# A change to a kernel

A Trainium2 kernel in raw Bass. Each change is traced through the code before it is run; then its result is given, and at the end why.

## The inputs

From the reference program:

~~~python
D_MODEL = 2048
BATCH = 1
SEQ = 256
DEPTH = 1
DEC_BATCH = 8
DEC_SEQ = 4
PAST_LEN = 2048
PAGE_SIZE = 128
N_MIXERS = 4
D_MIX = D_MODEL
D_GROUP = D_MIX // N_MIXERS
N_SUB = 4
D_SUB = D_GROUP // N_SUB
N_PROJ = 8
CONV_A_W = 31
POOL_WINDOWS = (2, 4, 8, 16)
POOL_BUF = max(POOL_WINDOWS) - 1
SCONV_W = 3
CHUNK = 128
D_FF = int(math.ceil(D_MODEL * 8 / 3 / 256) * 256)
EPS = 1e-6
kernel_name = "hybrid_conv_pool_sconv_sgu_decoder_step"
_drawn_inputs = setup_inputs
def setup_inputs(seed: int = 0) -> dict:
    key = jax.random.key(seed)
    ks = jax.random.split(key, 32)
    f32 = jnp.float32
    nrm = lambda k, shape, s: jax.random.normal(k, shape, f32) * s
    return {
        "x_prompt": nrm(ks[0], (BATCH, SEQ, D_MODEL), 1.0),
        "x_sample": nrm(ks[1], (DEC_BATCH, DEC_SEQ, D_MODEL), 1.0),
        "state_conv_a": nrm(ks[2], (DEPTH, DEC_BATCH, CONV_A_W - 1, D_GROUP), 0.5),
        "state_pool": nrm(ks[3], (DEPTH, DEC_BATCH, POOL_BUF, D_GROUP), 1.0),
        "state_sconv": nrm(ks[4], (DEPTH, DEC_BATCH, SCONV_W - 1, D_GROUP), 0.5),
        "norm_mix_g": 1.0 + nrm(ks[5], (DEPTH, D_MODEL), 0.05),
        "w_in": nrm(ks[6], (DEPTH, D_MODEL, N_PROJ * D_GROUP), D_MODEL ** -0.5),
        "conv_a_w": nrm(ks[7], (DEPTH, CONV_A_W, D_GROUP), CONV_A_W ** -0.5),
        "conv_a_b": nrm(ks[8], (DEPTH, D_GROUP), 0.02),
        "ln_a_g": 1.0 + nrm(ks[9], (DEPTH, D_GROUP), 0.05),
        "ln_a_b": nrm(ks[10], (DEPTH, D_GROUP), 0.02),
        "pool_w": nrm(ks[11], (DEPTH, N_SUB, D_SUB, D_SUB), D_SUB ** -0.5),
        "pool_scale": 1.0 + nrm(ks[12], (DEPTH, D_GROUP), 0.1),
        "sconv_w": nrm(ks[13], (DEPTH, SCONV_W, D_GROUP), SCONV_W ** -0.5),
        "sgu_ln_g": 1.0 + nrm(ks[14], (DEPTH, D_GROUP), 0.05),
        "sgu_ln_b": nrm(ks[15], (DEPTH, D_GROUP), 0.02),
        "sgu_w": nrm(ks[16], (DEPTH, N_SUB, CHUNK, CHUNK), CHUNK ** -0.5),
        "sgu_b": 1.0 + nrm(ks[17], (DEPTH, N_SUB, CHUNK), 0.05),
        "out_norm_g": 1.0 + nrm(ks[18], (DEPTH, D_MIX), 0.05),
        "w_out": nrm(ks[19], (DEPTH, D_MIX, D_MODEL), D_MIX ** -0.5),
        "norm_ffn_g": 1.0 + nrm(ks[20], (DEPTH, D_MODEL), 0.05),
        "w_gate": nrm(ks[21], (DEPTH, D_MODEL, D_FF), D_MODEL ** -0.5),
        "w_up": nrm(ks[22], (DEPTH, D_MODEL, D_FF), D_MODEL ** -0.5),
        "w_down": nrm(ks[23], (DEPTH, D_FF, D_MODEL), D_FF ** -0.5),
        "final_norm_g": 1.0 + nrm(ks[24], (D_MODEL,), 0.05),
    }
def setup_inputs(seed=0):
    import zlib
    import numpy as np
    out = dict(_drawn_inputs(seed))
    spreads = {}
    factors = {'conv_a_b': 3.422, 'ln_a_b': 7.105, 'sgu_ln_b': 2.856, 'sgu_b': 4.098}
    for name, (base, spread) in spreads.items():
        noise = np.random.default_rng([zlib.crc32(name.encode()), seed]).standard_normal(out[name].shape)
        drawn = base * np.exp(spread * noise) if base else spread * noise
        out[name] = __import__('jax').numpy.asarray(drawn.astype(out[name].dtype))
    for name, factor in factors.items():
        out[name] = (out[name] * factor).astype(out[name].dtype)
    return out
~~~

## The kernel

This version passes the check below. Parts that the changes do not touch are left out, as marked.

~~~python
from contextlib import ExitStack
import concourse.bass as bass
from concourse import mybir
from concourse.alu_op_type import AluOpType as ALU
ACT = mybir.ActivationFunctionType
F32 = mybir.dt.float32
F32R = mybir.dt.float32r
P = 128
D = 2048
KD = D // P
SEQ = 256
NB, NS = 8, 4
T = SEQ + NB * NS
GRP = 512
NG = GRP // P
F = 5632
NF = F // GRP
CW = 31
PW = 15
SW = 3
EPS = 1e-6
TK = 2
TILE = TK * GRP
RING = 4
BANKS = 6
XQ = 8
AHEAD = RING - 1
HALF_TILES, EARLY = 2, 6
# ... lines 29 to 45 left out
T_LOOP = T_U0 + PER
PER_DN = GRP // (TK * P)
BODY = 2 * PER + (D // GRP) * PER_DN
T_END = T_LOOP + (NF - 1) * BODY
TILES = T_END + (D // GRP) * PER_DN
# ... lines 51 to 53 left out
S_LOOP = S_U0 + 1
S_BODY = 2 + D // GRP
S_END = S_LOOP + (NF - 1) * S_BODY
# ... lines 57 to 81 left out
HT = T // 2
PIECES = [(0, slice(0, 4)), (0, slice(4, 8)), (0, slice(8, 12)), (0, slice(12, 16)),
# ... lines 84 to 94 left out
def use_of(strip, n):
    return NG * strip + n
def hybrid_step(nc, a, o):
    ctx = ExitStack()
    with ctx:
        def sb(name, cols, dt=F32):
            return ctx.enter_context(nc.sbuf_tensor(name, [P, cols], dt))
        def sem(name):
            return ctx.enter_context(nc.semaphore(name))
        def blocks(t, n=NG):
            return t.rearrange("p (n t) -> p n t", n=n)
# ... lines 106 to 110 left out
        wh, wl = sb("wh", RING * TILE, F32R), sb("wl", RING * TILE, F32R)
        X = blocks(x_sb, KD)
        XH, XL = blocks(xh_sb[:, :], KD), blocks(xl_sb[:, :], KD)
        MH, ML = blocks(mh_sb[:, :], KD), blocks(ml_sb[:, :], KD)
        NT = NG * T
# ... lines 116 to 118 left out
        T4, SQ = blocks(t4_sq[:, 0:NT]), blocks(t4_sq[:, NT:2 * NT])
# ... lines 120 to 135 left out
        sum_sq, one_sq = vt_sb[:, 0:T], vt_sb[:, T:2 * T]
        stat_h, stat_l = sb("stat_h", T, F32R), sb("stat_l", T, F32R)
        LOW, HIGH = slice(0, P // 2), slice(P // 2, P)
        ident, ones_d = (sb(n, P) for n in ("ident", "ones_d"))
# ... lines 140 to 149 left out
        WT = blocks(wt[:, :])
        PWV, BROW, INV = blocks(pw[:, :]), blocks(brow[:, 0:NG * P]), blocks(inv[:, :])
        def v(name, b):
            return vec[:, VROW[name] + b:VROW[name] + b + 1]
# ... lines 154 to 177 left out
        def squares_of(q):
            return (T1, T2, T4, SQ)[q // 2][:, q % 2 * TK:q % 2 * TK + TK, :]
        def last_square(b):
            return (T0, HU, SG, SQ)[b // NG][:, b % NG, :]
        GAINED = blocks(work[:, NT:4 * NT], 3 * NG)
        def gained(bs):
            return T0[:, bs.start - 3 * NG:bs.stop - 3 * NG, :] if bs.start >= 3 * NG else GAINED[:, bs, :]
        Y = x_sb.rearrange("p (h b t) -> p h b t", h=2, b=KD)
        TOKENS = [slice(h * HT, h * HT + HT) for h in range(2)]
        bank = [ctx.enter_context(nc.psum_tensor(f"bank{i}", [P, 512], F32)) for i in range(BANKS + 2)]
        raw_landed = [sem(f"raw_landed{i}") for i in range(RING)]
        x_landed = [sem(f"x_landed{i}") for i in range(XQ)]
        sgu_landed, mats_landed, hist_landed = (sem(n) for n in ("sgu_landed", "mats_landed", "hist_landed"))
        leading_hi = sem("leading_hi")
        first_landed = [sem(f"first_landed{t}") for t in range(HALF_TILES)]
        first_hi, first_lo, x0_landed = sem("first_hi"), sem("first_lo"), sem("x0_landed")
        hi_ready, lo_ready, tile_used = sem("hi_ready"), sem("lo_ready"), sem("tile_used")
        banks_full, banks_free = sem("banks_full"), sem("banks_free")
        misc_full, b_out, vt_ready = sem("misc_full"), sem("b_out"), sem("vt_ready")
        x_hi, x_lo, y_hi, y_lo = sem("x_hi"), sem("x_lo"), sem("y_hi"), sem("y_lo")
        const_ready, pads_ready, masked, zs_ready = (sem(n) for n in (
            "const_ready", "pads_ready", "masked", "zs_ready"))
        inv_filled, sums, pool_chain, dve_chain, act_chain = (sem(n) for n in ("inv_filled", "sums", "pool_chain", "dve_chain", "act_chain"))
        root_made, root_ready, var_used = sem("root_made"), sem("root_ready"), sem("var_used")
        gate_scaled, gate_sig, gate_ready, glu_ready, conv_done = (sem(n) for n in (
            "gate_scaled", "gate_sig", "gate_ready", "glu_ready", "conv_done"))
        pin_ready, cin_ready, pool_level, pooled = (sem(n) for n in ("pin_ready", "cin_ready", "pool_level", "pooled"))
        d_cent, d_unit, vn_ready, d_out = sem("d_cent"), sem("d_unit"), sem("vn_ready"), sem("d_out")
        a_cent, a_unit, a_act, a_out = sem("a_cent"), sem("a_unit"), sem("a_act"), sem("a_out")
        squares, x_squares, halved, quartered = sem("squares"), sem("x_squares"), sem("halved"), sem("quartered")
        stat_hi, stat_lo, lifted, summed = (sem(n) for n in ("stat_hi", "stat_lo", "lifted", "summed"))
        short_done, c_scaled, sums_dve = sem("short_done"), sem("c_scaled"), sem("sums_dve")
        pw_hi, pw_lo, pooled_hi, pooled_lo = sem("pw_hi"), sem("pw_lo"), sem("pooled_hi"), sem("pooled_lo")
        scaled = [sem(f"scaled{m}") for m in range(4)]
        mix_hi, mix_lo = [sem(f"mix_hi{m}") for m in range(4)], [sem(f"mix_lo{m}") for m in range(4)]
        conv_s_prod, conv_s_sum, conv_s_bias = (sem(n) for n in ("conv_s_prod", "conv_s_sum", "conv_s_bias"))
        z_biased, x_added, x2_squares, x2_added = (sem(n) for n in ("z_biased", "x_added", "x2_squares", "x2_added"))
# ... lines 215 to 220 stand in the diff
        def w_rows(w, row, col):
            return w[row:row + TK * P, col:col + GRP].rearrange("(k p) n -> p k n", k=TK)
        def tile_source(t):
            if t < T_OUT:
                s, kt = divmod(t, PER)
                return w_rows(a["w_in"], kt * TK * P, STRIPS[s] * GRP)
            if t < T_G0:
                _, s, m, half = OUT_TILES[t - T_OUT]
                return w_rows(a["w_out"], m * GRP + half * TK * P, s * GRP)
            if t < T_U0:
# ... lines 231 to 233 left out
            s, kt = divmod(t - T_END, PER_DN)
            return w_rows(a["w_down"], (NF - 1) * GRP + kt * TK * P, s * GRP)
        def loop_source(g, j):
            if j < PER or j >= BODY - PER:
                w, kt = (a["w_gate"], j) if j < PER else (a["w_up"], j - (BODY - PER))
                return w[kt * TK * P:(kt + 1) * TK * P, bass.ds(g * GRP + GRP, GRP)].rearrange("(k p) n -> p k n", k=TK)
            s, kt = divmod(j - PER, PER_DN)
            return w_down_rows(g, kt)[:, :, s * GRP:(s + 1) * GRP]
        def w_down_rows(g, kt):
            return a["w_down"][bass.ds(g * GRP + kt * TK * P, TK * P), :].rearrange("(k p) n -> p k n", k=TK)
        def slot(buf, t):
            return buf[:, (t % RING) * TILE:(t % RING + 1) * TILE]
        class Chain:
            def __init__(self, eng, s):
                self.eng, self.s, self.n = eng, s, 0
            def __call__(self, ins):
                self.n += 1
                ins.then_inc(self.s, 1)
                self.eng.wait_ge(self.s, self.n)
        def misc_bank(name):
            return bank[BANKS + MISC_AT[name] % 2]
        block = ctx.enter_context(nc.Block())
        def load_half(queue, t, k, landed):
            half = slot(raw, t)[:, k * GRP:(k + 1) * GRP]
            queue.dma_start(half, tile_source(t)[:, k, :]).then_inc(landed, 16)
        @block.sync
        def _(sp):
            def load(t, src, lo_count, landed_in):
                if lo_count is not None:
                    sp.wait_ge(lo_ready, lo_count)
                sp.dma_start(slot(raw, t).rearrange("p (k n) -> p k n", k=TK), src).then_inc(raw_landed[landed_in], 16)
            sp.dma_start(gx_sb[:, 0:KD + T], a["x"][:, 0:KD + T]).then_inc(x0_landed, 16)
            sp.dma_start(gx_sb[:, KD + T:KD + 2 * T], a["x"][:, KD + T:KD + 2 * T]).then_inc(x_landed[0], 16)
            for t in range(1, T_LOOP):
                if t < XQ:
                    at = slice(KD + t * TK * T, KD + (t + 1) * TK * T)
                    sp.dma_start(gx_sb[:, at], a["x"][:, at]).then_inc(x_landed[t], 16)
                if t >= HALF_TILES:
# ... lines 272 to 286 left out
            for t in range(T_END, TILES):
                load(t, tile_source(t), t - RING + 1, t % RING)
            for i, (h, bs) in enumerate(PIECES):
                sp.wait_ge(y_ready, i + 1)
                sp.dma_start(o["y"][:, h, bs, :], Y[:, h, bs, :]).then_inc(y_stored, 16)
            sp.wait_ge(y_stored, 16 * len(PIECES))
# ... lines 293 to 297 left out
        def _(pool):
            chain = Chain(pool, pool_chain)
            pool.memset(ones_d[:, :], -1.0 / D).then_inc(const_ready, 1)
# ... lines 301 to 304 left out
            pool.memset(mean_d[:, :].bitcast(F32), -1.0 / D).then_inc(const_ready, 1)
            pool.memset(mean_g[:, :].bitcast(F32), -1.0 / GRP).then_inc(const_ready, 1)
# ... lines 307 to 325 left out
            for l in range(1, NS):
                chain(pool.tensor_tensor(LAG[:, :, :, l:NS], V[:, :, :, 0:NS - l], lag_weights(l), ALU.mult))
                chain(pool.tensor_tensor(ZS[:, :, :, l:NS], ZS[:, :, :, l:NS], LAG[:, :, :, l:NS], ALU.add))
            pool.wait_ge(mix_lo[MIX_B], HALVES)
            pool.tensor_tensor(T2[:, :, SEQ:T].rearrange("p g (s r) -> p g s r", s=NB), ZS,
                               BROW[:, :, 0:NS].unsqueeze(2).to_broadcast([P, NG, NB, NS]), ALU.add).then_inc(zs_ready, 1)
            for b in range(1, KD - NG):
                pool.wait_ge(last_sq, b + 1)
                ins = pool.tensor_tensor(sum_sq, last_square(0) if b == 1 else sum_sq, last_square(b), ALU.add)
                if b == KD - NG - 1:
                    ins.then_inc(sums, 1)
                else:
                    chain(ins)
# ... lines 339 to 344 stand in the diff
                    act.wait_ge(tile_used, used)
                act.activation(slot(wh, t), slot(raw, t), ACT.Copy).then_inc(hi_ready, 1)
            def hi_at(t):
                if t < TILES:
                    hi(t, 16 * (t // RING + 1), t - RING + 1 if t >= RING else None)
            def square(src, ready, count, prior=None):
                act.wait_ge(ready, count)
                if prior is not None:
                    act.wait_ge(stat_lo, STATS.index(prior) + 1)
                act.activation(SQ, src, ACT.Square).then_inc(squares, 1)
            def root(name):
                _, r, t = SETS[name in IN_PAIR]
                act.wait_ge(misc_full, MISC_AT[name] + 1)
                act.activation(r, misc_bank(name)[:, 0:T], ACT.Abs_reciprocal_sqrt, bias=eps[:, :]).then_inc(root_made, 1)
                act.wait_ge(root_made, NORM[name] + 1)
                act.activation(t, r, ACT.Square, scale=0.5 ** 0.5).then_inc(root_ready, 1)
            def lift(name):
                act.wait_ge(quartered, STATS.index(name) + 1)
                src = B_SUM if name == "a_mean" else SQ
                act.activation(lifted_sum[LOW, :], src[HIGH, 0, :], ACT.Copy).then_inc(lifted, 1)
            def mixer_hi(m, src):
                for h in range(HALVES):
                    act.wait_ge(scaled[m], h * TK + TK)
                    act.activation(MH[:, m * NG + h * TK:m * NG + h * TK + TK, :], src[:, h * TK:h * TK + TK, :],
                                   ACT.Copy).then_inc(mix_hi[m], 1)
            def table(func):
                act.activation(scrap[:, :], ones_d[:, 0:1], func)
            def x_block(b):
                act.activation(XH[:, b, :], X[:, b, :], ACT.Copy, scale=mix_gain(b)).then_inc(x_hi, 1)
            def x_part(q):
                act.wait_ge(x_landed[q], 16)
                for b in range(q * TK, (q + 1) * TK):
                    x_block(b)
            def hi_half(t, k):
                act.wait_ge(*((first_landed[t], 16) if k == 0 else (raw_landed[t], 16)))
                half = slice(k * GRP, (k + 1) * GRP)
                act.activation(slot(wh, t)[:, half], slot(raw, t)[:, half], ACT.Copy).then_inc(first_hi if k == 0 else hi_ready, 1)
            def hi_first_half():
                act.wait_ge(first_landed[0], 16)
                for cols, made in ((slice(0, GRP // 2), leading_hi), (slice(GRP // 2, GRP), first_hi)):
# ... lines 385 to 393 stand in the diff
            act.wait_ge(x_landed[0], 16)
            x_block(1)
            hi_half(0, 1)
            x_part(1)
            hi_half(1, 0)
            hi_half(1, 1)
            for q in range(HALF_TILES, AHEAD):
                x_part(q)
                hi_at(q)
            for t in range(T_LOOP):
# ... lines 404 to 407 left out
                for q in range(min(2 * t, t + AHEAD), min(2 * t + 2, t + AHEAD + 1, XQ)):
                    act.activation(squares_of(q), X[:, q * TK:q * TK + TK, :], ACT.Square).then_inc(x_squares, 1)
# ... lines 410 to 415 left out
                if t == PER - 1:
                    for n in range(NG):
# ... lines 418 to 421 left out
                        act.activation(T0[:, n, :], bank[use_of(0, n) % BANKS][:, 0:T], ACT.Copy).then_inc(banks_free, 1)
# ... lines 423 to 425 left out
                if t == 13:
                    act.wait_ge(mats_landed, 32)
                    act.activation(PW_H, PWV, ACT.Copy).then_inc(pw_hi, 1)
                if t == 28:
                    for h in range(HALVES):
                        act.wait_ge(pooled, h * TK + TK)
                        act.activation(POOL_H[:, h * TK:h * TK + TK, :], T2[:, h * TK:h * TK + TK, :], ACT.Copy).then_inc(pooled_hi, 1)
                if t == 12:
                    table(ACT.Abs_reciprocal_sqrt)
                if t == 17:
                    act.wait_ge(banks_free, use_of(1, NG - 1) + 1)
# ... lines 437 to 440 left out
                    for b in range(NG):
                        act.activation(T1[:, b, 0:SEQ], G[:, b, 0:SEQ], ACT.Identity, bias=v("conv_a_b", b),
                                       scale=tap(0, b)).then_inc(conv_done, 1)
# ... lines 444 to 447 left out
                if t == 24:
                    act.wait_ge(banks_free, use_of(2, NG - 1) + 1)
                    act.dma_start(o["p"], PP[:, :, SEQ:]).then_inc(b_stored, 16)
                if 30 <= t <= 31:
                    for b in (0, 1) if t == 30 else (2, 3):
                        act.wait_ge(misc_full, MISC_AT[f"b{b}"] + 1)
                        act.activation(T2[:, b, :], misc_bank(f"b{b}")[:, 0:T], ACT.Copy,
                                       scale=v("pool_scale", b)).then_inc(b_out, 1)
# ... lines 456 to 461 left out
                if t == 42:
                    act.wait_ge(d_unit, 1)
                    for b in range(NG):
                        act.activation(T0[:, b, :], T0[:, b, :], ACT.Identity, bias=v("sgu_ln_b", b),
                                       scale=v("sgu_ln_g", b)).then_inc(vn_ready, 1)
                if t == 44:
                    for c in range(2):
                        act.wait_ge(misc_full, MISC_AT[f"vt{c}"] + 1)
                        act.activation(vt[:, c, :], misc_bank(f"vt{c}")[:, :], ACT.Copy).then_inc(vt_ready, 1)
# ... lines 471 to 477 left out
                if t == 56:
                    act.wait_ge(banks_free, use_of(6, NG - 1) + 1)
# ... lines 480 to 490 left out
                if t == 78:
                    act.wait_ge(a_stored, 16)
                    act.wait_ge(a_unit, 1)
                    for b in range(NG):
                        act.activation(SG[:, b, :], T1[:, b, :], ACT.Sigmoid, bias=v("ln_a_b", b),
                                       scale=v("ln_a_g", b))
                        act.activation(T1[:, b, :], T1[:, b, :], ACT.Identity, bias=v("ln_a_b", b),
                                       scale=v("ln_a_g", b)).then_inc(a_act, 1)
# ... lines 499 to 503 left out
                if t in Y_AT:
                    for b in range(Y_AT[t] * NG, Y_AT[t] * NG + NG):
                        act.wait_ge(banks_free, use_of(S_OUT + NG + b // NG, b % NG) + 1)
                        act.activation(XH[:, b, :], X[:, b, :], ACT.Copy, scale=v("norm_ffn_g", b)).then_inc(y_hi, 1)
                    if Y_AT[t] == NG - 1:
                        act.wait_ge(mix_lo[MIX_A], HALVES)
                    act.activation((T2, T4, SQ, T1)[Y_AT[t]], X[:, Y_AT[t] * NG:Y_AT[t] * NG + NG, :],
                                   ACT.Square).then_inc(x2_squares, 1)
                if t == T_U0:
                    for b in range(NG):
                        act.wait_ge(banks_free, use_of(S_G0, b) + 1)
# ... lines 515 to 517 left out
            def hidden_hi(count):
                for b in range(NG):
                    act.wait_ge(banks_free, count + b + 1)
                    act.activation(MH[:, b, :], HU[:, b, :], ACT.Copy).then_inc(h_hi, 1)
            hidden_hi(use_of(S_U0, 0))
            with act.Fori(0, NF - 1) as g:
                for j in range(BODY):
                    t = T_LOOP + j + AHEAD
                    hi(t, g * (16 * BODY // RING) + 16 * (t // RING + 1), g * BODY + (t - RING + 1))
                    if j == PER:
                        for b in range(NG):
                            act.wait_ge(banks_free, g * (S_BODY * NG) + (use_of(S_LOOP, b) + 1))
                            act.activation(T0[:, b, :], SG[:, b, :], ACT.Sigmoid).then_inc(ffn_sig, 1)
                    if j == BODY - 1:
                        hidden_hi(g * (S_BODY * NG) + use_of(S_LOOP + S_BODY - 1, 0))
            def last_squares(bs):
                for b in bs:
                    act.wait_ge(banks_free, use_of(S_END, b) + 1)
                    act.activation(last_square(b), X[:, b, :], ACT.Square).then_inc(last_sq, 1)
            def gain(m):
                for b in range(m * NG, m * NG + NG):
                    act.activation(gained(slice(b, b + 1))[:, 0, :], X[:, b, :], ACT.Copy, scale=v("final_norm_g", b)).then_inc(y_gained, 1)
            table(ACT.Abs_reciprocal_sqrt)
            for t in range(T_END, TILES):
                hi_at(t + AHEAD)
                if t > T_END and (t - T_END) % PER_DN == 0:
# ... lines 544 to 561 stand in the diff
            steps_done = [NG]
            def lo(t, count):
                dve.wait_ge(hi_ready, count)
                dve.tensor_tensor(slot(wl, t), slot(raw, t), slot(wh, t).bitcast(F32), ALU.subtract).then_inc(lo_ready, 1)
            def lo_at(t):
                if t < TILES:
                    lo(t, t + 1)
            def strip_block(strip, n, last_tile):
                if n < NG - 1:
                    dve.wait_ge(banks_full, full_at(strip, n))
                else:
                    dve.wait_ge(tile_used, last_tile + 1)
                return bank[use_of(strip, n) % BANKS]
            def in_block(strip, n):
                return strip_block(strip, n, (strip + 1) * PER - 1)
            def x_block(b):
                dve.wait_ge(x_hi, b + 1)
                dve.scalar_tensor_tensor(out=XL[:, b, :], in0=X[:, b, :], scalar=mix_gain(b),
# ... lines 580 to 583 left out
            def lo_half(t, k):
                dve.wait_ge(*((first_hi, t + 1) if k == 0 else (hi_ready, t + 1)))
                half = slice(k * GRP, (k + 1) * GRP)
                dve.tensor_tensor(slot(wl, t)[:, half], slot(raw, t)[:, half], slot(wh, t)[:, half].bitcast(F32),
                                  ALU.subtract).then_inc(first_lo if k == 0 else lo_ready, 1)
            def inv_root(name, dst, k_set=0):
# ... lines 590 to 592 left out
                dve.scalar_tensor_tensor(out=t, in0=misc_bank(name)[:, 0:T], scalar=-EPS, in1=t, op0=ALU.add,
                                         op1=ALU.mult).then_inc(var_used, 1)
                dve.wait_ge(var_used, k + 1)
                chain(dve.scalar_tensor_tensor(out=dst, in0=t, scalar=1.5, in1=r, op0=ALU.add, op1=ALU.mult))
            def fold(dst, src, i):
                dve.tensor_tensor(dst[:, 0:2, :], src[:, 0:2, :], src[:, 2:4, :], ALU.add).then_inc(halved, 1)
                dve.wait_ge(halved, i)
                dve.tensor_tensor(dst[:, 0, :], dst[:, 0, :], dst[:, 1, :], ALU.add).then_inc(quartered, 1)
                dve.wait_ge(quartered, i)
                if STATS[i - 1] not in ACROSS:
                    if i > 1:
                        dve.wait_ge(misc_full, MISC_AT[STATS[i - 2]] + 1)
                    dve.tensor_copy(stat_h[:, :], dst[:, 0, :]).then_inc(stat_hi, 1)
                    dve.wait_ge(stat_hi, i)
                    dve.tensor_tensor(stat_l[:, :], dst[:, 0, :], stat_h[:, :].bitcast(F32), ALU.subtract).then_inc(stat_lo, 1)
            def fold_across(dst, i):
# ... lines 609 to 611 left out
                dve.tensor_tensor(total, total, lifted_sum[LOW, :], ALU.add).then_inc(summed, 1)
                dve.wait_ge(misc_full, MISC_AT[STATS[i - 2]] + 1)
# ... lines 614 to 621 left out
            def mixer_lo(m, y):
                for h in range(HALVES):
                    bs, ms = slice(h * TK, h * TK + TK), slice(m * NG + h * TK, m * NG + h * TK + TK)
                    dve.wait_ge(mix_hi[m], h + 1)
                    dve.tensor_tensor(ML[:, ms, :], y[:, bs, :], MH[:, ms, :].bitcast(F32), ALU.subtract).then_inc(mix_lo[m], 1)
            def conv_steps(n):
                for i in range(steps_done[0], steps_done[0] + n):
# ... lines 629 to 631 left out
                    dve.scalar_tensor_tensor(out=acc, in0=src, scalar=tap(k, b), in1=acc, op0=ALU.mult,
                                             op1=ALU.add).then_inc(conv_done, 1)
# ... lines 634 to 638 left out
            def sample_sum(b):
                ys = T1[:, b, SEQ:].rearrange("p (s r) -> p s r", s=NB)
                dve.wait_ge(conv_s_prod, b + 1)
                dve.tensor_reduce(out=ys, in_=WINDOWS[b % 2], axis=mybir.AxisListType.X, op=ALU.add).then_inc(conv_s_sum, 1)
# ... lines 643 to 649 left out
            def pool_sums(dst, src, width):
                start = 2 * width - 1
                dve.tensor_tensor(dst[:, :, start:PL], src[:, :, start:PL], src[:, :, start - width:PL - width],
                                  ALU.add).then_inc(pool_level, 1)
            def pool_heads():
                for buf, first in ((LEV, 0), (LEV2, 1)):
                    bs = slice(first, NG, 2)
# ... lines 657 to 666 left out
            def residual(b, src):
                dve.tensor_tensor(X[:, b, :], src[:, 0:T], X[:, b, :], ALU.add).then_inc(banks_free, 1)
            def hidden(n, src):
                dve.tensor_tensor(HU[:, n, :], src[:, 0:T], SG[:, n, :], ALU.mult).then_inc(banks_free, 1)
# ... lines 671 to 691 left out
            for t in range(T_LOOP):
                if t + AHEAD < XQ:
                    x_part(t + AHEAD)
                if t == 15:
                    dve.wait_ge(hist_landed, 64)
                    dve.wait_ge(gate_ready, 1)
                    for n in range(NG):
                        src, dst, sig = two(in_block(1, n)[:, 0:T]), g_at(n, CW - 1), two(T0[:, n, :])
                        dve.tensor_tensor(dst[0], src[0], sig[0], ALU.mult).then_inc(glu_ready, 1)
                        dve.tensor_tensor(dst[1], src[1], sig[1], ALU.mult).then_inc(banks_free, 1)
                if t == 23:
                    for n in range(NG):
                        src, dst, s = two(in_block(2, n)[:, 0:T]), p_at(n, PW), two(s_bc[:, :])
# ... lines 705 to 721 left out
                if t == 55:
                    for n in range(NG):
                        src, dst, ch = two(in_block(6, n)[:, 0:T]), c_at(n, SW - 1), two(T0[:, n, :])
# ... lines 725 to 797 left out
                if t == 28:
                    for h in range(HALVES):
                        bs = slice(h * TK, h * TK + TK)
# ... lines 801 to 828 left out
                if t in (46, 48):
                    bs = slice(t - 46, t - 44)
                    dve.wait_ge(mats_landed, 32)
                    for n in range(bs.start, bs.stop):
                        dve.wait_ge(misc_full, MISC_AT[f"z{n}"] + 1)
                        src, dst = (z.rearrange("p (c i) -> p c i", c=2) for z in (misc_bank(f"z{n}")[:, 0:SEQ], T2[:, n, 0:SEQ]))
# ... lines 835 to 850 left out
                if t == 56:
                    dve.wait_ge(banks_free, use_of(6, NG - 1) + 1)
# ... lines 853 to 895 left out
                if t == T_G0 + 1:
                    dve.wait_ge(x2_squares, 2)
                    dve.tensor_tensor(T2, T2, T4, ALU.add).then_inc(x2_added, 1)
                    dve.wait_ge(x2_squares, 4)
                    dve.tensor_tensor(SQ, SQ, T1, ALU.add).then_inc(x2_added, 1)
                if t == T_G0 + 2:
                    dve.wait_ge(x2_added, 2)
                    dve.tensor_tensor(SQ, SQ, T2, ALU.add).then_inc(x2_added, 1)
# ... lines 904 to 908 left out
                if t == T_U0 - 1:
                    for n in range(NG):
                        src = strip_block(S_G0, n, t)
                        dve.tensor_tensor(SG[:, n, :], src[:, 0:T], s_bc[:, :], ALU.mult).then_inc(banks_free, 1)
                if t == T_U0 + 1:
                    silu(0)
                if t == T_LOOP - 1:
                    dve.wait_ge(ffn_scaled, NG)
                    for n in range(NG):
                        hidden(n, strip_block(S_U0, n, t))
# ... lines 919 to 921 left out
            with dve.Fori(0, NF - 1) as g:
                def loop_block(i, n, j):
# ... lines 924 to 927 left out
                    return bank[use_of(S_LOOP + i, n) % BANKS]
                for j in range(BODY):
# ... lines 930 to 932 left out
                    if j == PER - 1:
                        for n in range(NG):
                            src = loop_block(0, n, j)
                            dve.tensor_tensor(SG[:, n, :], src[:, 0:T], s_bc[:, :], ALU.mult).then_inc(banks_free, 1)
                    if PER < j < BODY - PER and j % PER_DN == PER_DN - 1:
                        s = (j - PER) // PER_DN
                        for n in range(NG):
                            residual(s * NG + n, loop_block(1 + s, n, j))
# ... lines 941 to 943 left out
                        dve.wait_ge(ffn_scaled, g * NG + 2 * NG)
                        for n in range(NG):
                            hidden(n, loop_block(S_BODY - 1, n, j))
                            if n % TK == TK - 1:
                                for m in range(n - TK + 1, n + 1):
                                    hidden_lo(m, g * NG + (NG + m + 1))
                        lo(t, g * BODY + (t + 1))
            for t in range(T_END, TILES - 1):
                lo_at(t + AHEAD)
                if (t - T_END) % PER_DN == PER_DN - 1:
# ... lines 954 to 973 stand in the diff
                dve.scalar_tensor_tensor(out=t, in0=r, scalar=0.5, in1=r, op0=ALU.mult, op1=ALU.mult).then_inc(polished[0], 1)
            def times_var(h):
                dve.wait_ge(polished[h], 1)
                t = SETS[0][2][:, TOKENS[h]]
                dve.scalar_tensor_tensor(out=t, in0=misc_bank(("s3a", "s3b")[h])[:, TOKENS[h]], scalar=-EPS, in1=t,
                                         op0=ALU.add, op1=ALU.mult).then_inc(polished[h], 1)
            def last_root(h):
                dve.wait_ge(polished[h], 2)
                r, t = (SETS[0][i][:, TOKENS[h]] for i in (1, 2))
                dve.scalar_tensor_tensor(out=s_bc[:, TOKENS[h]], in0=t, scalar=1.5, in1=r, op0=ALU.add,
                                         op1=ALU.mult).then_inc(polished[h], 1)
            def piece(i):
# ... lines 986 to 1004 stand in the diff
            def into(name):
                i = MISC_AT[name]
                if i >= 2:
                    s, count = TAKEN[MISC[i - 2]]
                    pe.wait_ge(SEMS[s], count)
                return misc_bank(name)
            def mean_of(name, weights=mean_g):
                M = into(name)
                pe.wait_ge(stat_lo, STATS.index(name) + 1)
                if name in ACROSS:
                    pe.matmul(M[:, 0:T], weights[:, :], stat_h[:, :], start=True, stop=True).then_inc(misc_full, 1)
                else:
                    pe.matmul(M[:, 0:T], weights[:, :], stat_h[:, :], start=True, stop=False)
                    pe.matmul(M[:, 0:T], weights[:, :], stat_l[:, :], start=False, stop=True).then_inc(misc_full, 1)
            def turn(name, parts):
                for out, in_ in parts:
                    last = pe.transpose(out, in_, ident[:, :])
                last.then_inc(misc_full, 1)
            def products(t, banks, moving, first, last, free_count, moving_ready=None):
                W_H, W_L = (slot(x, t).rearrange("p (k n) -> p k n", k=TK) for x in (wh, wl))
                if moving_ready is not None:
                    pe.wait_ge(*moving_ready)
                for n in range(NG):
                    if first and not (isinstance(free_count, int) and free_count + n <= 0):
                        pe.wait_ge(banks_free, free_count + n)
                    for k in range(TK):
                        hi_, lo_ = moving(k)
                        cols = slice(n * P, (n + 1) * P)
                        pe.matmul(banks[n][:, 0:T], W_H[:, k, cols], hi_, start=(first and k == 0), stop=False)
                        pe.matmul(banks[n][:, 0:T], W_H[:, k, cols], lo_, start=False, stop=False)
                        mm = pe.matmul(banks[n][:, 0:T], W_L[:, k, cols], hi_, start=False, stop=(last and k == TK - 1))
                    if last and n < NG - 1:
                        mm.then_inc(banks_full, 1)
                mm.then_inc(tile_used, 1)
            def strip_banks(strip):
                return [bank[use_of(strip, n) % BANKS] for n in range(NG)]
            def tile(t, strip, kt, tiles, xh, xl, base, moving_ready=None):
                pe.wait_ge(lo_ready, t + 1)
# ... lines 1043 to 1047 left out
            def by_kind(t, ks, hi_made, lo_made):
                W_H, W_L = (slot(x, t).rearrange("p (k n) -> p k n", k=TK) for x in (wh, wl))
# ... lines 1050 to 1065 left out
                for k in ks:
                    for n in range(NG):
                        mm = pe.matmul(bank[n][:, 0:T], W_L[:, k, n * P:(n + 1) * P], XH[:, t * TK + k, :], start=False, stop=False)
                return mm
            for t in range(HALF_TILES):
                by_kind(t, (0,), (first_hi, t + 1), (first_lo, t + 1))
                by_kind(t, (1,), (hi_ready, t + 1), (lo_ready, t + 1)).then_inc(tile_used, 1)
            for t in range(HALF_TILES, EARLY):
                by_kind(t, range(TK), (hi_ready, t + 1), (lo_ready, t + 1)).then_inc(tile_used, 1)
            for t in range(EARLY, T_LOOP):
# ... lines 1076 to 1088 left out
                if 29 <= t <= 30:
                    for b in (0, 1) if t == 29 else (2, 3):
                        M = into(f"b{b}")
# ... lines 1092 to 1096 left out
                        pe.matmul(M[:, 0:T], PW_L[:, b, :], POOL_H[:, b, :], start=False, stop=True).then_inc(misc_full, 1)
# ... lines 1098 to 1103 left out
                if t == 43:
                    pe.wait_ge(vn_ready, NG)
                    for c in range(2):
                        M = into(f"vt{c}")
                        turn(f"vt{c}", [(M[:, b * P:(b + 1) * P], T0[:, b, c * P:(c + 1) * P]) for b in range(NG)])
                if t in (45, 47):
                    pe.wait_ge(vt_ready, 2)
                    pe.wait_ge(masked, 1)
                    for b in (0, 1) if t == 45 else (2, 3):
                        M, cols = into(f"z{b}"), slice(b * P, (b + 1) * P)
                        for c in range(2):
                            mm = pe.matmul(M[:, c * P:(c + 1) * P], vt[:, c, cols], WT[:, b, :], start=True, stop=True)
                        mm.then_inc(misc_full, 1)
# ... lines 1117 to 1128 left out
            with pe.Fori(0, NF - 1) as g:
                for j in range(BODY):
                    t = T_LOOP + j
                    down = PER <= j < BODY - PER
                    if down:
                        i, kt = (j - PER) // PER_DN + 1, (j - PER) % PER_DN
                        tiles, xh, xl, base = PER_DN, MH, ML, kt * TK
                    else:
                        i, kt = (0, j) if j < PER else (S_BODY - 1, j - (BODY - PER))
                        tiles, xh, xl, base = PER, XH, XL, kt * TK
                    pe.wait_ge(lo_ready, g * BODY + (t + 1))
# ... lines 1140 to 1156 stand in the diff
    from concourse.bass_utils import run_bass_kernel_spmd
    def rows(name):
        r = np.asarray(inputs[name]).reshape(-1, P)
        if name == "conv_a_w":
            r = r.reshape(CW, NG, P).swapaxes(0, 1).reshape(-1, P)
        return r.T
    def history(name, width, new):
        h = np.asarray(inputs[name])[0].reshape(NB, width, NG, P).transpose(3, 2, 0, 1)
        return np.pad(h, ((0, 0), (0, 0), (0, 0), (0, new))).reshape(P, NG, NB * (width + new))
    tokens = np.concatenate([np.asarray(inputs["x_prompt"])[0], np.asarray(inputs["x_sample"]).reshape(NB * NS, D)])
    host = {
        "x": np.concatenate([rows("norm_mix_g"), tokens.reshape(T, KD, P).transpose(2, 1, 0).reshape(P, KD * T)], axis=1),
# ... lines 1169 to 1178 left out
    shapes = {"y": (P, 2, KD, HT), "a": (P, NG, GL - SEQ), "p": (P, NG, PL - SEQ), "c": (P, NG, CL - SEQ),
# ... lines 1180 to 1189 left out
    y = got["out_y"].transpose(1, 3, 2, 0).reshape(T, D)
    def state(x, kept):
        def last(r):
            r = r[..., -kept:]
            return np.ascontiguousarray(r.transpose(2, 3, 1, 0).reshape(1, -1, kept, GRP))
# ... lines 1195 to 1199 left out
~~~

## The check

Each version is built for the chip and then run in the instruction-level simulator with its race detector on. The run must end, and the outputs must be finite and agree with the reference within bounds. A version can fail by a data race, a semaphore race, a deadlock, NaN or inf, wrong values, a read of memory that it has not written, or a refusal by the build. The simulator fills memory that was never written with NaN and refuses most reads of bytes that still belong to an earlier tile. The race detector takes semaphore waits and drains, with what follows from them, as order. Queue order serves between TensorE's matmuls and transposes, except in the row-tile case below; on another engine it does not order a compute instruction's write after an earlier compute instruction's read, whatever the distance. It also counts as data races, when nothing orders them, two engines on one PSUM bank and 32-partition quadrant, reads included; two matmuls from different row tiles of one tiling mode into one bank and quadrant; and two Pool instructions in which different Q7 cores both read or both write the same 16 partitions, the cores being counted from each operand's start partition. A wait on an engine's compute instruction covers its earlier compute instructions. Most reads of SBUF or PSUM bytes last written under another tensor's name are refused, padding included.

## Change 1, to the kernel above

~~~diff
--- before.py
+++ after.py
@@ -215,6 +215,7 @@
         ffn_silu, ffn_scaled = sem("ffn_silu"), sem("ffn_scaled")
         ffn_sig, h_hi, h_lo = sem("ffn_sig"), sem("h_hi"), sem("h_lo")
         a_stored, b_stored, v_stored, c_stored = (sem(n) for n in ("a_stored", "b_stored", "v_stored", "c_stored"))
+        half_full, half_added = sem("half_full"), sem("half_added")
         last_sq, y_ready, y_stored = sem("last_sq"), sem("y_ready"), sem("y_stored")
         y_gained, s3_root, polished = sem("y_gained"), sem("s3_root"), [sem(f"polished{h}") for h in range(2)]
         SEMS = {"b_out": b_out, "vt_ready": vt_ready, "var_used": var_used, "d_cent": d_cent, "a_cent": a_cent, "z_biased": z_biased}
@@ -339,6 +340,9 @@
         @block.scalar
         def _(act):
             chain = Chain(act, act_chain)
+            for t in range(HALF_TILES):
+                load_half(act, t, 0, first_landed[t])
+                load_half(act, t, 1, raw_landed[t])
             def hi(t, landed, used):
                 act.wait_ge(raw_landed[t % RING], landed)
                 if used is not None:
@@ -385,9 +389,6 @@
                     act.activation(slot(wh, 0)[:, cols], slot(raw, 0)[:, cols], ACT.Copy).then_inc(made, 1)
             act.wait_ge(const_ready, 1)
             table(ACT.Copy)
-            for t in range(HALF_TILES):
-                load_half(act, t, 0, first_landed[t])
-                load_half(act, t, 1, raw_landed[t])
             act.wait_ge(x0_landed, 16)
             x_block(0)
             hi_first_half()
@@ -544,18 +545,31 @@
                     m = (t - T_END) // PER_DN - 1
                     last_squares(range(m * NG, m * NG + NG))
                     gain(m)
-            last_squares(range(KD - NG, KD - 1))
-            for h in range(2):
-                act.wait_ge(banks_free, use_of(S_END, KD - 1) + 1 + h)
-                act.activation(last_square(KD - 1)[:, TOKENS[h]], X[:, KD - 1, TOKENS[h]], ACT.Square).then_inc(last_sq, 1)
-            for h, name in enumerate(("s3a", "s3b")):
+            def half_square(h, n):
+                act.wait_ge(half_added, h * NG + n + 1)
+                act.activation(last_square(KD - NG + n)[:, TOKENS[h]], X[:, KD - NG + n, TOKENS[h]], ACT.Square).then_inc(last_sq, 1)
+            def half_gain(h):
+                for b in range(KD - NG, KD):
+                    act.activation(gained(slice(b, b + 1))[:, 0, TOKENS[h]], X[:, b, TOKENS[h]], ACT.Copy,
+                                   scale=v("final_norm_g", b)).then_inc(y_gained, 1)
+            def last_rsqrt(h):
+                name = ("s3a", "s3b")[h]
                 act.wait_ge(misc_full, MISC_AT[name] + 1)
                 act.activation(SETS[0][1][:, TOKENS[h]], misc_bank(name)[:, TOKENS[h]], ACT.Abs_reciprocal_sqrt,
                                bias=eps[:, :]).then_inc(s3_root, 1)
+            for n in range(NG):
+                half_square(0, n)
+            half_square(1, 0)
+            act.wait_ge(sums, 1)
+            last_rsqrt(0)
+            half_square(1, 1)
+            half_square(1, 2)
+            half_gain(0)
+            half_square(1, 3)
+            last_rsqrt(1)
             act.wait_ge(s3_root, 2)
             act.activation(SETS[0][2][:, TOKENS[1]], SETS[0][1][:, TOKENS[1]], ACT.Square, scale=0.5 ** 0.5).then_inc(polished[1], 1)
-            act.wait_ge(sums, 1)
-            gain(KD // NG - 1)
+            half_gain(1)
         @block.vector
         def _(dve):
             chain = Chain(dve, dve_chain)
@@ -954,20 +968,23 @@
                     s = (t - T_END) // PER_DN
                     for n in range(NG):
                         residual(s * NG + n, strip_block(S_END + s, n, t))
-            s, t = D // GRP - 1, TILES - 1
-            for n in range(NG - 1):
-                residual(s * NG + n, strip_block(S_END + s, n, t))
-                if n == 1:
-                    dve.wait_ge(sums, 1)
-                    dve.wait_ge(last_sq, KD - NG + 1)
-                    dve.tensor_tensor(one_sq, sum_sq, SQ[:, 0, :], ALU.add).then_inc(sums_dve, 1)
-                if n == 2:
-                    dve.wait_ge(last_sq, KD - NG + 2)
-                    dve.wait_ge(sums_dve, 1)
-                    dve.tensor_tensor(one_sq, one_sq, SQ[:, 1, :], ALU.add).then_inc(sums_dve, 1)
-            src = strip_block(S_END + s, NG - 1, t)
-            for h in range(2):
-                dve.tensor_tensor(X[:, KD - 1, TOKENS[h]], src[:, TOKENS[h]], X[:, KD - 1, TOKENS[h]], ALU.add).then_inc(banks_free, 1)
+            def half_residual(h, n):
+                src, ts = bank[use_of(S_END + D // GRP - 1, n) % BANKS], TOKENS[h]
+                dve.wait_ge(half_full, h * NG + n + 1)
+                dve.tensor_tensor(X[:, KD - NG + n, ts], src[:, ts], X[:, KD - NG + n, ts], ALU.add).then_inc(half_added, 1)
+            def half_sum(h, i):
+                ts = TOKENS[h]
+                dve.wait_ge(last_sq, KD - NG + h * NG + i + 1)
+                if i:
+                    dve.wait_ge(sums_dve, 2 * h + 1)
+                dve.tensor_tensor(one_sq[:, ts], (one_sq if i else sum_sq)[:, ts], SQ[:, i, ts], ALU.add).then_inc(sums_dve, 1)
+            half_residual(0, 0)
+            half_residual(0, 1)
+            dve.wait_ge(sums, 1)
+            half_sum(0, 0)
+            half_residual(0, 2)
+            half_sum(0, 1)
+            half_residual(0, 3)
             def halved_square():
                 dve.wait_ge(s3_root, 1)
                 r, t = (SETS[0][i][:, TOKENS[0]] for i in (1, 2))
@@ -986,19 +1003,26 @@
                 h, bs = PIECES[i]
                 n = bs.stop - bs.start
                 dve.wait_ge(polished[h], 3)
-                dve.wait_ge(y_gained, KD if h else bs.stop)
+                dve.wait_ge(y_gained, KD + NG if h and bs.stop > KD - NG else KD if h else bs.stop)
                 dve.scalar_tensor_tensor(out=Y[:, h, bs, :], in0=gained(bs)[:, :, TOKENS[h]], scalar=1.0,
                                          in1=s_bc[:, TOKENS[h]].unsqueeze(1).to_broadcast([P, n, HT]),
                                          op0=ALU.mult, op1=ALU.mult).then_inc(y_ready, 1)
+            half_residual(1, 0)
             halved_square()
             times_var(0)
             last_root(0)
             piece(0)
+            half_residual(1, 1)
+            half_sum(1, 0)
+            half_residual(1, 2)
+            half_sum(1, 1)
             piece(1)
+            half_residual(1, 3)
+            piece(2)
             times_var(1)
-            piece(2)
+            piece(3)
             last_root(1)
-            for i in range(3, len(PIECES)):
+            for i in range(4, len(PIECES)):
                 piece(i)
         @block.tensor
         def _(pe):
@@ -1140,17 +1164,45 @@
                     products(t, strip_banks(S_LOOP + i), lambda k: (xh[:, base + k, :], xl[:, base + k, :]), kt == 0,
                              kt == tiles - 1, g * (NG * S_BODY) + (use_of(S_LOOP + i, 0) - BANKS + 1),
                              (h_lo, g * NG + NG) if j == PER else None)
-            for t in range(T_END, TILES):
+            for t in range(T_END, TILES - 1):
                 s, kt = divmod(t - T_END, PER_DN)
                 tile(t, S_END + s, kt, PER_DN, MH, ML, kt * TK, (h_lo, (NF - 1) * NG + kt * TK + TK) if s == 0 else None)
-            for h, name in enumerate(("s3a", "s3b")):
-                M, ts = into(name), TOKENS[h]
-                pe.wait_ge(sums_dve, 2)
-                pe.matmul(M[:, ts], ones_d[:, :], one_sq[:, ts], start=True, stop=False)
-                pe.wait_ge(last_sq, KD - 1)
-                pe.matmul(M[:, ts], ones_d[:, :], SQ[:, NG - 2, ts], start=False, stop=False)
-                pe.wait_ge(last_sq, KD + h)
-                pe.matmul(M[:, ts], ones_d[:, :], SQ[:, NG - 1, ts], start=False, stop=True).then_inc(misc_full, 1)
+            t = TILES - 1
+            banks = strip_banks(S_END + D // GRP - 1)
+            W_H, W_L = (slot(x, t).rearrange("p (k n) -> p k n", k=TK) for x in (wh, wl))
+            def half_block(n, k, h):
+                cols, m, ts = slice(n * P, (n + 1) * P), NG - TK + k, TOKENS[h]
+                pe.matmul(banks[n][:, ts], W_H[:, k, cols], MH[:, m, ts], start=False, stop=False)
+                pe.matmul(banks[n][:, ts], W_H[:, k, cols], ML[:, m, ts], start=False, stop=False)
+                mm = pe.matmul(banks[n][:, ts], W_L[:, k, cols], MH[:, m, ts], start=False, stop=k == TK - 1)
+                if k == TK - 1:
+                    mm.then_inc(half_full, 1)
+            S3 = [misc_bank(name) for name in ("s3a", "s3b")]
+            def last_sums(h):
+                ts = TOKENS[h]
+                pe.wait_ge(sums_dve, 2 * h + 2)
+                pe.matmul(S3[h][:, ts], ones_d[:, :], one_sq[:, ts], start=True, stop=False)
+                pe.wait_ge(last_sq, KD - NG + h * NG + NG - 1)
+                pe.matmul(S3[h][:, ts], ones_d[:, :], SQ[:, NG - 2, ts], start=False, stop=False)
+            def last_statistic(h):
+                ts = TOKENS[h]
+                pe.wait_ge(last_sq, KD - NG + h * NG + NG)
+                pe.matmul(S3[h][:, ts], ones_d[:, :], SQ[:, NG - 1, ts], start=False, stop=True).then_inc(misc_full, 1)
+            into("s3a")
+            into("s3b")
+            pe.wait_ge(lo_ready, t + 1)
+            for n in range(NG):
+                for k in range(TK):
+                    half_block(n, k, 0)
+            half_block(0, 0, 1)
+            last_sums(0)
+            half_block(0, 1, 1)
+            last_statistic(0)
+            for n in range(1, NG):
+                for k in range(TK):
+                    half_block(n, k, 1)
+            last_sums(1)
+            last_statistic(1)
 def kernel(**inputs):
     import numpy as np
     import concourse.bacc as bacc
~~~

### Trace

1. The diff, hunk by hunk.
 - Semaphores `half_full` and `half_added` are added.
 - On the scalar queue, the four `load_half` DMAs for `HALF_TILES` move ahead of `act.wait_ge(const_ready, 1)` and the table load. They touch raw slots 0 and 1, `first_landed` and `raw_landed`.
 - The ACT tail becomes `half_square`, `half_gain` and `last_rsqrt`, touching SQ, X, the gained buffers, `last_sq`, `y_gained` and `s3_root`.
 - The DVE tail becomes `half_residual` and `half_sum`, touching the last strip's banks, X blocks 12 to 15, `one_sq`, `half_added` and `sums_dve`.
 - `piece` gets a new `y_gained` count, and the pieces interleave with residuals of half 1.
 - On PE, tile TILES-1 leaves the `tile` loop and is issued per token half through `half_block`, with `last_sums` and `last_statistic` between.

2. The early DMAs. Do they overwrite anything? They are the first writes of raw slots 0 and 1, and their consumers still wait on `first_landed[t]` and `raw_landed[t]` at 16 in `hi_half` and `hi_first_half`. Nothing on ACT between the old and new place is a wait that the loads need. This closes.

3. Constants. NG=4, KD=16, TK=2, T=288, HT=144, TOKENS[0]=0..143, TOKENS[1]=144..287. PER_DN = 512/(2*128) = 2, so TILES-1 is strip 3 of the last down projection with kt=1, and TILES-2 is its kt=0. The latter goes through `tile` with `tiles` 2 and kt 0, presumably opening the banks with `start` and not closing them; lines 1043 to 1047 are left out. `half_block` uses `m = NG - TK + k` = 2+k, which equals the old base kt*TK = 2. All its matmuls have `start=False`, so they accumulate onto bits set over all 288 columns. The arithmetic matches.

4. The semaphore counts in the half order. ACT emits `half_square` in the order (0,0),(0,1),(0,2),(0,3),(1,0),(1,1),(1,2),(1,3), so `last_sq` reaches 13..20. `half_sum(0,0)` waits 12+0+0+1=13, `half_sum(0,1)` 14, `half_sum(1,0)` 17 and `half_sum(1,1)` 18. `last_sums(0)` waits `sums_dve` 2 and `last_sq` 15, and `last_statistic(0)` waits 16; for half 1 the counts are 4, 19 and 20. DVE emits `half_added` as (0,0)..(0,3), then (1,0)..(1,3), giving 1..8, which agrees with `h * NG + n + 1`. PE emits `half_full` 1..4 for half 0, then 5..8. Each of these semaphores is incremented by one engine only.

5. Can the tail deadlock? PE issues half 0, then half_block(0,0,1), then waits `sums_dve` 2. DVE reaches that with residuals (0,0),(0,1), `sums`, `half_sum(0,0)`, residual (0,2), `half_sum(0,1)`, needing only `half_full` 3 and `last_sq` 14. `last_statistic(0)` needs `last_sq` 16, which needs `half_added` 4, that is residual (0,3). `half_square(1,0)` needs `half_added` 5, hence `half_full` 5, given by half_block(0,1,1), which follows `last_sums(0)`. DVE `halved_square` waits `s3_root` 1, from `last_rsqrt(0)` after `half_square(1,0)`; residual (1,0) precedes it on DVE. `half_gain(0)` follows `half_square(1,2)`, needing `half_added` 7, and DVE reaches residual (1,2) with `last_sq` 17. `piece(3)` needs `y_gained` 16, given by `half_gain(0)`. No cycle appears.

6. The banks in the last tile. Which engine touches `banks[0]`, and when? PE runs eight half-0 blocks; after half_block(0,1,0) comes `mm.then_inc(half_full, 1)`, making it 1. DVE runs `dve.wait_ge(half_full, h * NG + n + 1)` with 1 and then reads `src[:, ts]`, columns 0..143 of `banks[0]`, on 128 partitions. PE proceeds through n=1,2,3 and then `half_block(0, 0, 1)`, whose three matmuls write columns 144..287 of the same `banks[0]`, on the same quadrants.

7. Does any wait put the DVE read before that write? The PE waits in the tail are `into("s3a")`, `into("s3b")`, `lo_ready` t+1, and then nothing until `last_sums(0)`, which stands after `half_block(0, 0, 1)`. The first two and `lo_ready` precede even half_block(0,0,0), so they cannot cover a residual that waits for that block's completion. `half_added` is waited on by ACT alone. Conversely, DVE waits only `half_full` 1, which covers PE up to half_block(0,1,0), not the half-1 matmuls. The read of `banks[0]` in half_residual(0,0) and the write in half_block(0,0,1) are therefore unordered. The Trainium skill's page "PSUM — Partial Sum Buffer" states that a TensorE write and a VectorE read on one bank and quadrant collide even at disjoint columns. Splitting the columns into halves does not separate them.

8. Do the other half-1 blocks share the fault? half_block(0,1,1) follows the wait for `sums_dve` 2, whose increment comes after residuals (0,0) to (0,2) on DVE, so it is ordered after the read of bank 0. Blocks n=1..3 follow `last_statistic(0)`, which waits `last_sq` 16, hence `half_added` 4 and all half-0 reads. Residual (1,n) waits for bank n's final half-1 matmul. Only the pair in step 7 remains open, and it occurs on every schedule as an unordered pair.

9. The statistic banks. `misc_bank` alternates by parity, and "s3a" and "s3b" were consecutive statistics in the former loop. If their entries are adjacent (`MISC_AT` is left out), ACT and DVE reading s3a while PE writes s3b use different banks.

10. The gained buffers. Blocks 12..15 go to T0, which `last_square(0..3)` also used; ACT waits `sums` 1 before `half_gain(0)`, so Pool's reads are over. That closes.

11. Y over X. Y has h outermost, so half 1, blocks 8..11 occupy x_sb columns (16+8)*144 = 3456 up to 4032, which are X blocks 12 and 13. If PIECES has a half-1 slice ending at 12, `piece` waits only `y_gained` 16, while `half_gain(1)` reads X blocks 12 and 13, TOKENS[1], and takes the count to 17..20. `polished[1]` comes from an ACT Square issued before `half_gain(1)`, so it does not cover those reads. That would be a second race, but the half-1 entries of PIECES are left out.

12. Weighing. Counts, values and progress hold together. The certain fault is the unordered pair on `banks[0]`: VectorE's half_residual(0,0) read against TensorE's half_block(0,0,1) write. The X overlap is a possible second race, later. The forecast is a data race by PSUM bank conflict.

Verdict before the run: it fails with a data race (chance of passing: 4 in 100).

### Result

The version failed with a data race.

~~~text
PsumBankConflict: PSUM bank conflict (core 0): DVE READ(bank0) and the earlier PE WRITE(bank0) both use PSUM bank 0, partitions 0-31, and nothing orders them: the earlier instruction is PE instruction #8690 and engine DVE is only synchronized with PE instructions through #8671.
Prior Instruction I-6791 :  PE Matmult out=[dt.float32@bank0_set+144:[[512, 128], [1, 144]]] in=[dt.float32r@mh_sb_set+720:[[4608, 128], [1, 144]], dt.float32r@wh_set+3072:[[4096, 128], [1, 128]]] start_tensor_calc=False stop_tensor_calc=False tile_size=(128, 128) tile_position=(0, 0) 
Current Instruction I-2748 : DVE TensorTensor wait:S[half_full]>=1 out=[dt.float32@x_sb_set+3472:[[4624, 128], [1, 144]]] in=[dt.float32@bank0_set:[[512, 128], [1, 144]], dt.float32@x_sb_set+3472:[[4624, 128], [1, 144]]] op=AluOpType.add  update:S[half_added]++1
~~~

## Trying a fix

Steps 6 and 7 found it: PE #8690 opens half_block(0, 0, 1), 18 matmuls past #8671, which half_full 1 covers. PE must wait for half_added 1 there. Step 11's gap likely has a half-1 piece ending past block 8; its y_gained count must be KD + NG.

~~~diff
--- before.py
+++ after.py
@@ -1004,5 +1004,5 @@
                 n = bs.stop - bs.start
                 dve.wait_ge(polished[h], 3)
-                dve.wait_ge(y_gained, KD + NG if h and bs.stop > KD - NG else KD if h else bs.stop)
+                dve.wait_ge(y_gained, KD + NG if h and bs.stop > KD // 2 else KD if h else bs.stop)
                 dve.scalar_tensor_tensor(out=Y[:, h, bs, :], in0=gained(bs)[:, :, TOKENS[h]], scalar=1.0,
                                          in1=s_bc[:, TOKENS[h]].unsqueeze(1).to_broadcast([P, n, HT]),
@@ -1195,4 +1195,5 @@
                 for k in range(TK):
                     half_block(n, k, 0)
+            pe.wait_ge(half_added, 1)
             half_block(0, 0, 1)
             last_sums(0)
~~~

half_added 1 comes from half_residual(0, 0), which needs only half_full 1, already issued by PE, so the wait orders the bank 0 read without a cycle. Half-1 pieces past block 8 now wait for all of half_gain(1), which waits for no piece. Later increments of half_added come from DVE alone. The remaining risk is another late race in left-out lines, such as the parity of the s3a and s3b banks. Chance of passing: 88 in 100.

The patched version stopped with an error in the simulator.

~~~text
RuntimeError: I-6792: start=False matmul into bank0 outside an open accumulation group in that PSUM bank (none started, already stopped, or the data belongs to another group): missing start=True?
~~~

### A second try, on top of the first

The run shows the first fault gone and another, which it hid, standing in its place. With the added wait, I-6792 is likely the first matmul of half_block(0, 0, 1), which was I-6791. The last tile but one opens each bank over 288 columns; half_block(0, 1, 0) then closes bank0 with stop=k == TK - 1, so half 1 accumulates with start=False into a stopped group. start=True on that tile alone would discard half 1's partial sum. Leaving half 0 unstopped would make VectorE read an open group, which no printed line does. So each half needs a complete group of its own: the last strip's two tiles are both issued per half, four blocks from start to stop, as the z banks hold two column groups.

~~~diff
--- before.py
+++ after.py
@@ -1165,16 +1165,16 @@
                              kt == tiles - 1, g * (NG * S_BODY) + (use_of(S_LOOP + i, 0) - BANKS + 1),
                              (h_lo, g * NG + NG) if j == PER else None)
-            for t in range(T_END, TILES - 1):
+            for t in range(T_END, TILES - PER_DN):
                 s, kt = divmod(t - T_END, PER_DN)
                 tile(t, S_END + s, kt, PER_DN, MH, ML, kt * TK, (h_lo, (NF - 1) * NG + kt * TK + TK) if s == 0 else None)
             t = TILES - 1
             banks = strip_banks(S_END + D // GRP - 1)
-            W_H, W_L = (slot(x, t).rearrange("p (k n) -> p k n", k=TK) for x in (wh, wl))
-            def half_block(n, k, h):
-                cols, m, ts = slice(n * P, (n + 1) * P), NG - TK + k, TOKENS[h]
-                pe.matmul(banks[n][:, ts], W_H[:, k, cols], MH[:, m, ts], start=False, stop=False)
+            def half_block(n, m, h):
+                k, cols, ts = m % TK, slice(n * P, (n + 1) * P), TOKENS[h]
+                W_H, W_L = (slot(x, TILES - PER_DN + m // TK).rearrange("p (k n) -> p k n", k=TK) for x in (wh, wl))
+                pe.matmul(banks[n][:, ts], W_H[:, k, cols], MH[:, m, ts], start=m == 0, stop=False)
                 pe.matmul(banks[n][:, ts], W_H[:, k, cols], ML[:, m, ts], start=False, stop=False)
-                mm = pe.matmul(banks[n][:, ts], W_L[:, k, cols], MH[:, m, ts], start=False, stop=k == TK - 1)
-                if k == TK - 1:
+                mm = pe.matmul(banks[n][:, ts], W_L[:, k, cols], MH[:, m, ts], start=False, stop=m == NG - 1)
+                if m == NG - 1:
                     mm.then_inc(half_full, 1)
             S3 = [misc_bank(name) for name in ("s3a", "s3b")]
@@ -1193,13 +1193,15 @@
             pe.wait_ge(lo_ready, t + 1)
             for n in range(NG):
-                for k in range(TK):
+                pe.wait_ge(banks_free, use_of(S_END + D // GRP - 1, n) - BANKS + 1)
+                for k in range(NG):
                     half_block(n, k, 0)
             pe.wait_ge(half_added, 1)
             half_block(0, 0, 1)
             last_sums(0)
-            half_block(0, 1, 1)
+            for k in range(1, NG):
+                half_block(0, k, 1)
             last_statistic(0)
             for n in range(1, NG):
-                for k in range(TK):
+                for k in range(NG):
                     half_block(n, k, 1)
             last_sums(1)
~~~

Each half now starts and stops its own group. The second start clears only written-bits, and every half-0 read is ordered before it through half_added or last_statistic(0). The banks_free wait replaces the one in products; both tiles stay in their ring slots, and no printed wait needs their tile_used counts. half_full keeps its eight counts. The remaining risks are left-out lines of tile, a mistaken count, or another late race. Chance of passing: 83 in 100.

The patched version passed the check.

The run confirms the two halves as separate accumulation groups behind the `half_added` wait; the patched version was not run on a chip. The patch cures the race but gives up the last strip's full-width first tile. The `y_gained` hunk guesses at left-out `PIECES` entries and no run tested it alone; the opening of the banks is likewise a guess at `tile`. "18 matmuls past #8671" is false: 18 lie between, so #8690 is the 19th. "which waits for no piece" is false too: `half_gain(1)` follows `half_square(1, 3)`, which needs `half_residual(1, 3)`, and DVE issues that after `piece(0)` and `piece(1)`. Both are half-0 pieces, so the new count closes no cycle. That each half needs a complete group is not shown, since no run left half 0 unstopped.

## Why change 1 failed

The check calls it a data race when two engines use one PSUM bank and quadrant unordered, and the Trainium skill's "PSUM — Partial Sum Buffer" agrees, disjoint columns included. Before the change a strip's last tile finished all columns of a bank before its residual read, and `products` waited for `banks_free` before that bank's next use.

The runs showed a second fault. The simulator refuses these matmuls with `start=False` into a bank whose group has been stopped, so half 1 as written cannot add to the group that half 0 stopped.

A chip could be harmed by the race: the page reports wrong reads when accesses coincide, and the 18 intervening matmuls leave slack but no order. The stop is another matter: by that page `last_mm` has no observable effect on hardware, a matmul without `first_mm` adds wherever the bit is set, and a synchronised read of a partial sum in the middle of a group is allowed. The regrouping in the second try therefore answers the simulator's refusal; the `half_added` wait is what removes the race.

The trace in hindsight. Steps 6 and 7 decided it and hold. Step 8's limit to that pair holds too: `sums_dve` 2 and `last_sq` 16 cover the later half-1 writes.

Step 3 followed the written-bits, not the group: it missed that `stop=k == TK - 1` in half 0 closes the bank to half 1, so step 12's claim that values hold did not survive the simulator's refusal in the second run, which says nothing against its counts and progress.

Step 11's second race was never reported. Its arithmetic stands, (16+8)*144 = 3456 to 4032, X blocks 12 and 13, but it rests on unseen half-1 entries of `PIECES`. The patched version waits `KD + NG` when `bs.stop > KD // 2`, which covers a slice ending at 12, so that fault stays a possibility that no run settled.

Steps 3 and 9 rested partly on left-out lines. The patched version ended without deadlock and without a conflict on the statistic banks, which agrees with steps 5 and 9, though its order differs slightly.

To carry over. When a matmul tile is split by columns so that VectorE or ScalarE can drain one part early, check that no later matmul targets the same PSUM bank and quadrant without being ordered after that read, since disjoint columns do not separate them. Check also that the first part's stop does not close an accumulation group that the second part still adds to.
